# A change to a kernel

A Trainium2 kernel in raw Bass. Each change is traced through the code before it is run; then its result is given, and at the end why.

## The inputs

From the reference program:

~~~python
D_MODEL = 1024
BATCH = 1
SEQ = 1024
DEPTH = 1
CHUNK = 64
Q_BLOCK = 128
MEM_LEN = 256
EPS = 1e-6
MLA_HEADS = 4
MLA_Q_RANK = 256
MLA_KV_RANK = 128
MLA_NOPE = 64
MLA_ROPE = 32
MLA_V = 128
ROPE_THETA = 10000.0
FOX_HEADS = 4
FOX_DIM = 64
CHK_HEADS = 4
CHK_DIM = 64
CHK_LEFT = 8
BAND = (CHK_LEFT + 1) * CHUNK
REL_MAX = 128
REL_SIZE = (CHUNK - 1) + REL_MAX + 1
A_WIDTH = MLA_HEADS * MLA_V
B_WIDTH = FOX_HEADS * FOX_DIM
C_WIDTH = CHK_HEADS * CHK_DIM
MIX_WIDTH = A_WIDTH + B_WIDTH + C_WIDTH
IN_SIZES = (MLA_Q_RANK, MLA_KV_RANK, MLA_ROPE,
            B_WIDTH, B_WIDTH, B_WIDTH, FOX_HEADS,
            C_WIDTH, C_WIDTH, C_WIDTH)
IN_WIDTH = sum(IN_SIZES)
IN_SPLIT_POINTS = tuple(int(v) for v in np.cumsum(IN_SIZES)[:-1])
CROSS_HEADS = 4
CROSS_DIM = 128
CROSS_WIDTH = CROSS_HEADS * CROSS_DIM
FFN_HIDDEN = ((-(-(8 * D_MODEL) // 3) + 255) // 256) * 256
DEPTH_2 = 2
N_A = DEPTH_2 // 2
N_B = DEPTH_2 - N_A
EXPAND = 2
A_WIDTH_2 = EXPAND * D_MODEL
def setup_inputs(seed=0):
    out = dict(first_inputs(seed))
    for name, value in second_inputs(seed + 1).items():
        if name != "x":
            out[name + "_2"] = value
    return out
def setup_inputs(seed=0):
    import zlib
    import numpy as np
    out = dict(_drawn_inputs(seed))
    spreads = {}
    factors = {'norm_cross': 8.0,
     'norm_mem': 8.0,
     'norm_g_2': 4.283,
     'ada_b_2': 3.867,
     'a_scale_2': 3.146,
     'kv_norm_g_2': 8.0,
     'kv_ada_b_2': 8.0,
     'b_sinks_2': 50.548,
     'rel_bias_2': 3.385}
    for name, (base, spread) in spreads.items():
        noise = np.random.default_rng([zlib.crc32(name.encode()), seed]).standard_normal(out[name].shape)
        drawn = base * np.exp(spread * noise) if base else spread * noise
        out[name] = jnp.asarray(drawn.astype(out[name].dtype))
    for name, factor in factors.items():
        out[name] = (out[name] * factor).astype(out[name].dtype)
    return out
~~~

## The kernel

This version passes the check below. Parts that the changes do not touch are left out, as marked.

~~~python
from contextlib import ExitStack
import numpy as np
import concourse.bass as bass
from concourse import mybir
F32 = mybir.dt.float32
F32R = mybir.dt.float32r
BF16 = mybir.dt.bfloat16
ALU = mybir.AluOpType
ACT = mybir.ActivationFunctionType
AX = mybir.AxisListType
P = 128
D = 1024
T = 1024
NK = D // P
HALF = 512
QT = T // P
# ... lines 17 to 21 left out
HD = 64
# ... lines 23 to 29 left out
SWA_HEADS = 16
# ... lines 31 to 59 left out
C_ID, C_ONE, C_CNT, C_EPS = 0, P, 2 * P, 2 * P + 64
# ... lines 61 to 63 left out
def build(nc, dram, out):
    ctx = ExitStack()
    with ctx:
# ... lines 67 to 77 left out
        sink_row = sb("sink_row", [P, SWA_HEADS])
# ... lines 79 to 81 left out
        cact = sb("cact", [P, 8])
# ... lines 83 to 87 left out
        ident, ones = cf[:, C_ID:C_ID + P], cf[:, C_ONE:C_ONE + P]
# ... lines 89 to 98 left out
        h_hi, h_lo = sb("h_hi", [P, NK, T], F32R), sb("h_lo", [P, NK, T], F32R)
        mraw, kv_hi, kv_lo = shared([("mraw", [P, 6, T], F32), ("kv_hi", [P, T], F32R), ("kv_lo", [P, T], F32R)])
        swa_bias, p3, pt3 = shared([("swa_bias", [P, SWA_HEADS, 2 * P], F32), ("p3", [P, 4, 2 * P], F32),
# ... lines 102 to 129 left out
        (swa_q, swa_z, swa_k, swa_v, osb3, gtmp) = shared([
            ("swa_q", [P, NK, T], F32), ("swa_z", [P, NK, T], F32), ("swa_k", [P, 2, T], F32),
# ... lines 132 to 136 left out
        def bank(b, n=HALF, at=0):
            return ps[:, b * HALF + at:b * HALF + at + n]
        def pair(p):
            return ps[:, 2 * p * HALF:2 * (p + 1) * HALF]
        chk_vec_d = nc.dram_tensor("chk_vec_d", [HEADS, P, CHK_VEC], F32, kind="Internal").ap()
        swa_vec_d = nc.dram_tensor("swa_vec_d", [SWA_HEADS, P, SWA_VEC], F32, kind="Internal").ap()
# ... lines 143 to 146 left out
        strip_done = [sem(f"strip_done{q}") for q in range(2)]
# ... lines 148 to 174 left out
        kv_k, kv_vt, kv_turned, kv_v, bin_q, bin_z = (sem(n) for n in (
            "kv_k", "kv_vt", "kv_turned", "kv_v", "bin_q", "bin_z"))
# ... lines 177 to 180 left out
        def need(eng, semaphore, value):
            if not isinstance(value, int) or value > 0:
                eng.wait_ge(semaphore, value)
        def strip_split(eng, s, i=0, per=0):
            eng.wait_ge(split_ready[s % 2], s // 2 + 1 + (per // 2) * i)
        def strip_through(eng, s, i=0, per=0):
            eng.wait_ge(strip_done[s % 2], s // 2 + 1 + (per // 2) * i)
# ... lines 188 to 195 left out
        def norm_plan(src, nk, sq, sq_sum, rms, stat, which="a", width=T):
# ... lines 197 to 228 left out
        def norm_rstd_ready(eng, n):
            eng.wait_ge(n["sem"]["rstd"], n["done"] + 1)
        def split_plan(order, src, hi, lo, gain, shift=None, norm=None, tmp=None):
            p = dict(order=order, at={k: i for i, k in enumerate(order)}, src=src, hi=hi, lo=lo, gain=gain, shift=shift, norm=norm,
# ... lines 233 to 236 left out
        def split_high(act, p, k):
            i = p["at"][k]
            if p["norm"]:
                act.wait_ge(norm_scaled, p["scaled"] + i + 1)
                src = p["tmp"][:, i % 2, :]
                if p["shift"] is None:
                    ins = act.copy(p["hi"](k), src)
                else:
                    ins = act.activation(p["hi"](k), src, ACT.Identity, bias=p["shift"](k))
            else:
                ins = act.activation(p["hi"](k), p["src"](k), ACT.Copy, scale=p["gain"](k))
# ... lines 248 to 253 left out
        def split_low(dve, p, k):
            i = p["at"][k]
            dve.wait_ge(norm_hi, p["split"] + i + 1)
            hi = rows(p["hi"](k))
            if p["norm"]:
                dve.scalar_tensor_tensor(out=p["lo"](k), in0=p["tmp"][:, i % 2, :], scalar=p["shift"](k), in1=hi,
                                         op0=ALU.add, op1=ALU.subtract).then_inc(norm_lo, 1)
            else:
                dve.scalar_tensor_tensor(out=p["lo"](k), in0=p["src"](k), scalar=p["gain"](k), in1=hi,
# ... lines 263 to 269 left out
        def split_there(eng, p, k=None):
            eng.wait_ge(norm_lo, p["split"] + (len(p["order"]) if k is None else p["at"][k] + 1))
        x_tile = lambda k: xT[:, k, :]
        h_hi_tile, h_lo_tile = (lambda k: h_hi[:, k, :]), (lambda k: h_lo[:, k, :])
        in_order = list(range(NK))
# ... lines 275 to 297 left out
        sp_q = split_plan(in_order, x_tile, h_hi_tile, h_lo_tile, lambda k: gmod[:, 1, k:k + 1],
                          lambda k: adav[:, 24 + k:25 + k], n_kv, tmp5)
        def product(pe, acc, slot, pieces, width=T, before=None, free=None, start=True, stop=True):
            spans = [(a, min(a + HALF, width)) for a in range(0, width, HALF)]
            for j, (w, hi, lo) in enumerate(pieces):
                if before:
                    before(j)
                first, last = start and j == 0, stop and j == len(pieces) - 1
                w_hi, w_lo = split_hi[:, slot, w, :], split_lo[:, slot, w, :]
                for a, b in spans:
                    pe.matmul(acc[:, a:b], w_hi, hi[:, a:b], start=first, stop=False)
                    pe.matmul(acc[:, a:b], w_hi, lo[:, a:b], start=False, stop=False)
                for a, b in spans:
                    mm = pe.matmul(acc[:, a:b], w_lo, hi[:, a:b], start=False, stop=last)
                if free and j < len(pieces) - 1:
                    mm.then_inc(free, 1)
            return mm
        def product_values(pe, accs, slot, kk, hi, lo, first, last):
            w_hi = split_hi[:, slot, 4 * kk:4 * kk + 4, :].rearrange("p a n -> p (a n)")
            w_lo = split_lo[:, slot, 4 * kk:4 * kk + 4, :].rearrange("p a n -> p (a n)")
            for t, acc in enumerate(accs):
                tok = slice(t * P, (t + 1) * P)
                pe.matmul(acc, hi[:, tok], w_hi, start=first, stop=False)
                pe.matmul(acc, hi[:, tok], w_lo, start=False, stop=False)
                mm = pe.matmul(acc, lo[:, tok], w_hi, start=False, stop=last)
            return mm
        def h_pieces(order=range(NK)):
            return [(k, h_hi[:, k, :], h_lo[:, k, :]) for k in order]
        all_h = h_pieces()
        def as_split(pe, p):
            return lambda j: split_there(pe, p, p["order"][j])
        def attention_plan(name, units, per_group, ahead, probs, pt, finish):
# ... lines 330 to 339 left out
            a["slot"], a["before"], ends, at = {}, {}, [], 0
            for u, unit in enumerate(units):
# ... lines 342 to 345 left out
                a["before"][u] = gone[-1] if gone else None
# ... lines 347 to 367 left out
        def batch_copied(eng, a, b):
            kind, n, _ = a["batches"][b]
            if kind == "group":
                eng.wait_ge(a["o_mid"], n)
            else:
                eng.wait_ge(a["copied_" + kind], n)
        def unit_scores(a, u):
            return bank(a["slot"][u], a["units"][u]["n"])
# ... lines 376 to 378 left out
        def attention_pe(pe, a, ready=None):
            units, per = a["units"], a["per"]
            def scores(u):
                unit, old = units[u], a["before"][u]
# ... lines 383 to 386 left out
                elif old is not None:
                    pe.wait_ge(a["max_ready"], old + 1)
                at = unit_scores(a, u)
                for group in unit["scores"]:
                    for j, (q, k, lo, hi) in enumerate(group):
                        mm = pe.matmul(at[:, lo:hi], q, k, start=j == 0, stop=j == len(group) - 1)
                mm.then_inc(a["scored"], 1)
            def turn(u):
                pe.wait_ge(a["exp_done"], u + 1)
                probs = unit_probs(a, u)
                for b, w, b0, nb in a["of_unit"][u]:
                    if b >= 2:
                        batch_copied(pe, a, b - 2)
                    for j in range(nb):
                        mm = pe.transpose(bank(4 + b % 2, P, j * P), probs[:, (b0 + j) * P:(b0 + j + 1) * P], ident)
                    mm.then_inc(a["turned"], 1)
            def weigh(u):
                unit, g = units[u], u // per
                o = bank(6 + g % 2, unit["dv"], (u % per) * unit["dv"])
# ... lines 406 to 414 left out
            def turn_group(g):
# ... lines 416 to 419 left out
                for j in range(4):
                    mm = pe.transpose(bank(4 + b % 2, P, j * P), src[:, j * P:(j + 1) * P], ident)
# ... lines 422 to 431 left out
        def attention_dve(dve, a, link):
            units, per = a["units"], a["per"]
            def maximum(u):
                unit, old = units[u], a["before"][u]
# ... lines 436 to 451 left out
            def copy(u):
                for b, w, b0, nb in a["of_unit"][u]:
                    if a["batches"][b][0] == "dve":
                        dve.wait_ge(a["turned"], w + 1)
                        need(dve, a["weighted"], w - 3)
                        dve.tensor_copy(a["pt"][:, w % 4, 0:nb * P], bank(4 + b % 2, nb * P)).then_inc(a["copied_dve"], 1)
# ... lines 458 to 470 left out
            def normalise(g):
# ... lines 472 to 475 left out
                o = bank(6 + g % 2, per * dv).rearrange("p (h d) -> p h d", d=dv)
# ... lines 477 to 481 left out
            def finish_group(g):
                f = a["finish"]
                src = bank(4 + a["of_group"][g] % 2)
                dve.wait_ge(a["o_turned"], g + 1)
                turned = src.rearrange("p (f q) -> p f q", q=P)
                if f["gate"] is None:
                    dve.wait_ge(a["o_hi"], g + 1)
                    dve.tensor_tensor(f["lo"](g), turned, rows(f["hi"](g)), ALU.subtract).then_inc(a["o_mid"], 1)
                else:
                    need(dve, a["o_lo"], g)
                    dve.tensor_tensor(gtmp[:, :].rearrange("p (f q) -> p f q", q=P), turned, f["gate"](g), ALU.mult)\
                       .then_inc(a["o_mid"], 1)
            def split_gated(g):
                f = a["finish"]
                dve.wait_ge(a["o_hi"], g + 1)
                dve.tensor_tensor(f["lo"](g), gtmp[:, :].rearrange("p (f q) -> p f q", q=P), rows(f["hi"](g)),
                                  ALU.subtract).then_inc(a["o_lo"], 1)
            gated_outputs = a["finish"] and a["finish"]["gate"] is not None
            lag = a["lag"]
            for u in a["steps"]:
# ... lines 502 to 510 left out
                elif 0 <= u < len(units):
# ... lines 512 to 522 left out
        def attention_act(act, a):
            units, per = a["units"], a["per"]
            def exponential(u):
                unit, old = units[u], a["before"][u]
# ... lines 527 to 530 left out
                act.activation(p, unit_scores(a, u) if unit["bias"] is None else p, ACT.Exp,
                               bias=negmax[:, u:u + 1], accum_out=rowsum[:, u:u + 1]).then_inc(a["exp_done"], 1)
            def copy(u):
                for b, w, b0, nb in a["of_unit"][u]:
                    if a["batches"][b][0] == "act":
                        act.wait_ge(a["turned"], w + 1)
                        need(act, a["weighted"], w - 3)
                        act.copy(a["pt"][:, w % 4, 0:nb * P], bank(4 + b % 2, nb * P)).then_inc(a["copied_act"], 1)
            def sink(g):
                u0, u1 = g * per, (g + 1) * per
                act.wait_ge(a["sink_arg"], g + 1)
                act.activation(rowmax[:, u0:u1], rinv[:, u0:u1], ACT.Exp).then_inc(a["sink_exp"], 1)
            def finish_group(g):
                f = a["finish"]
                if f["gate"] is None:
                    act.wait_ge(a["o_turned"], g + 1)
                    src = bank(4 + a["of_group"][g] % 2).rearrange("p (f q) -> p f q", q=P)
# ... lines 548 to 550 left out
                act.copy(f["hi"](g), src).then_inc(a["o_hi"], 1)
# ... lines 552 to 562 left out
        def key_banks(n):
            return [(lo, min(lo + HALF, n)) for lo in range(0, n, HALF)]
# ... lines 565 to 567 left out
        for t in range(QT):
            q_tok = slice(t * P, (t + 1) * P)
            for h in range(HEADS):
                n = (t + 1) * P
                sc = [[(mla_q[0:96, h, q_tok], mla_k[0:96, h, lo:hi], lo, hi)] for lo, hi in key_banks(n)]
                sc[-1].append((ident_bf, chunk_mask, t * P, n))
                mix_units.append(unit(sc, n, [mla_v[:, kb, h * P:(h + 1) * P] for kb in range(t + 1)]))
        for t in range(QT):
            q_tok = slice(t * P, (t + 1) * P)
            for h in range(HEADS):
                n = (t + 1) * P
                r = slice(HD * (h % 2), HD * (h % 2) + HD)
                f = slice(32 * h, 32 * h + 32)
                sc = [[(fox_q[r, h // 2, q_tok], fox_k[r, h // 2, lo:hi], lo, hi),
                       (aug_q[f, q_tok], aug_k[f, lo:hi], lo, hi)] for lo, hi in key_banks(n)]
                sc[-1].append((ident_bf, causal_mask, t * P, n))
                mix_units.append(unit(sc, n, [vbc[:, kb, h * HD:(h + 1) * HD] for kb in range(t + 1)]))
        for t in range(QT):
            q_tok = slice(t * P, (t + 1) * P)
            first = max(0, t - 4)
            for h in range(HEADS):
                r = slice(HD * (h % 2), HD * (h % 2) + HD)
                n = (t + 1 - first) * P
                sc = [[(chk_q[r, h // 2, q_tok], chk_k[r, h // 2, first * P + lo:first * P + hi], lo, hi)]
                      for lo, hi in key_banks(n)]
                mix_units.append(unit(sc, n, [vbc[:, kb, 256 + h * HD:256 + (h + 1) * HD] for kb in range(first, t + 1)],
                                      bias=chk_bias[:, h, CHK_SPAN - n:CHK_SPAN]))
        cross_units = []
        for t in range(QT):
# ... lines 597 to 604 stand in the diff
                r = slice(HD * (h % 2), HD * (h % 2) + HD)
                kv = h // 8
                swa_units.append(unit(
                    [[(swa_q[r, h // 2, t * P:(t + 1) * P], swa_k[r, kv, first * P:(t + 1) * P], 0, n)]], n,
                    [swa_v[:, kb, kv * HD:(kv + 1) * HD] for kb in range(first, t + 1)],
                    bias=swa_bias[:, h, 2 * P - n:2 * P], sink=sinks[:, h:h + 1], sink_index=h // 8 * 8))
        mix_columns = ((0, 512), (512, 768), (768, 1024))
        att_mix = attention_plan("mix", mix_units, HEADS, 2, p1, pt1, None)
        att_mix["dst"] = lambda g: ytok[:, g % QT, mix_columns[g // QT][0]:mix_columns[g // QT][1]]
        def mixed_square(act, g):
            a, b = mix_columns[g // QT]
            act.wait_ge(att_mix["normed"], g + 1)
            need(act, y_sq, g - 1)
            act.activation(sq[:, (g % 2) * HALF:(g % 2) * HALF + b - a], ytok[:, g % QT, a:b], ACT.Square,
                           accum_out=ystat[:, 0, g:g + 1]).then_inc(y_sq, 1)
        def mixed_root(act, p0, p1):
            a, b = mix_columns[p0]
            act.wait_ge(y_sq, QT * p1)
            act.activation(ystat[:, 1, QT * p0:QT * p1], ystat[:, 0, QT * p0:QT * p1], ACT.Sqrt, bias=eps,
                           scale=1.0 / (b - a)).then_inc(y_rms, 1)
        def mixed_inverse(dve, p0, p1):
            dve.wait_ge(y_rms, 2 if p0 else 1)
            dve.reciprocal(ystat[:, 2, QT * p0:QT * p1], ystat[:, 1, QT * p0:QT * p1]).then_inc(y_inv, 1)
            dve.wait_ge(y_inv, 2 if p0 else 1)
        def mixed_scale(dve, part, t):
            a, b = mix_columns[part]
            g = QT * part + t
            dve.tensor_scalar(ytok[:, t, a:b], ytok[:, t, a:b], ystat[:, 2, g:g + 1], None, ALU.mult).then_inc(y_scaled, 1)
        def mixed_act(act, g):
            mixed_square(act, g)
            if g == 2 * QT - 3:
                mixed_root(act, 0, 1)
        def mixed_dve(dve, g):
            if g == 2 * QT - 1:
                mixed_inverse(dve, 0, 1)
            if g >= 2 * QT:
                mixed_scale(dve, 0, g - 2 * QT)
        att_mix["after_act"], att_mix["after_dve"] = mixed_act, mixed_dve
# ... lines 643 to 653 stand in the diff
        swa_one = vflat[0:33, 2 * CHK_VEC:2 * CHK_VEC + SWA_VEC]
        at = 2 * CHK_VEC + SWA_VEC
        chk_vec = vflat[0:HEADS, at:at + CHK_VEC]
        swa_vec = vflat[0:SWA_HEADS, at + CHK_VEC:at + CHK_VEC + SWA_VEC]
        at += CHK_VEC + SWA_VEC
        chk_tab = [vflat[:, at:at + HEADS], vflat[0:REL_SIZE - P, at + HEADS:at + 2 * HEADS]]
        swa_tab = vflat[0:33, at + 2 * HEADS:at + 2 * HEADS + SWA_HEADS]
        assert at + 2 * HEADS + SWA_HEADS <= QT * HALF
        block = ctx.enter_context(nc.Block())
        @block.sync
        def _(sp):
            def load_strip(s, i=0, per=0):
                if not (isinstance(i, int) and s + per * i < 2):
                    strip_split(sp, s - 2, i, per)
                src = dram["strips"][s + per * i] if isinstance(i, int) else \
                    dram["strips"][bass.ds(i * per + s, 1)].rearrange("a p n -> p (a n)")
                sp.dma_start(raw[:, s % 2, :], src).then_inc(raw_loaded[s % 2], 16)
            def load_ada(i, k):
                need(sp, ada_summed, 8 * i + (k - 2 if k >= 3 else (-1, 0, -2)[k]))
                src = dram["ada"][i * 8 + k] if isinstance(i, int) else \
                    dram["ada"][bass.ds(i * 8 + k, 1)].rearrange("a p n -> p (a n)")
                sp.dma_start(ada_raw[:, k % 3, :], src).then_inc(ada_loaded[k % 3], 16)
            sp.dma_start(cols[:, :], dram["cols"]).then_inc(consts_in, 16)
            sp.dma_start(cf[:, :], dram["cf"]).then_inc(consts_in, 16)
            sp.dma_start(mem_raw[:, :, :], dram["memT"]).then_inc(mem_in, 16)
# ... lines 679 to 683 left out
            sp.dma_start(sinks, dram["sinks"].to_broadcast([P, SWA_HEADS])).then_inc(late_in, 16)
# ... lines 685 to 711 left out
        def _(pool):
            def split(r, i=0):
                pool.wait_ge(raw_loaded[r], 16 * i + 16)
                need(pool, strip_done[r], i)
                hi = split_hi[:, r, :, :].rearrange("p a n -> p (a n)")
                lo = split_lo[:, r, :, :].rearrange("p a n -> p (a n)")
                pool.tensor_tensor(hi, raw[:, r, :], ones[:, 0:1].to_broadcast([P, D]), ALU.mult).then_inc(hi_split, 1)
                pool.wait_ge(hi_split, 2 * i + r + 1)
                pool.tensor_tensor(lo, raw[:, r, :], rows(hi), ALU.subtract).then_inc(split_ready[r], 1)
# ... lines 721 to 731 left out
        def _(pe):
            for j in range(4):
                s = S_MEMK + j
                strip_split(pe, s)
                product(pe, bank(j // 2, MEM, (j % 2) * MEM), s % 2,
                        [(k, mem_hi[:, k, :], mem_lo[:, k, :]) for k in range(NK)], MEM,
                        before=as_split(pe, sp_mem) if j == 0 else None).then_inc(strip_done[s % 2], 1)
                if j == 0:
                    pe.wait_ge(consts_in, 16 * 2)
                    pe.wait_ge(mem_sq, 3)
                    for k in range(4):
                        mm = pe.matmul(bank(6, MEM), ones, sq[:, k * MEM:(k + 1) * MEM], start=k == 0, stop=k == 3)
                    mm.then_inc(mem_summed, 1)
            pe.wait_ge(mem_rstd, 2)
            for t in range(2):
                mm = pe.transpose(bank(4, P, t * P), mem_raw[:, 0, t * P:(t + 1) * P], ident)
            mm.then_inc(rstd_turned, 1)
            for j in range(4):
                s = S_MEMV + j
                strip_split(pe, s)
                for kk in range(2):
                    k = 2 * j + kk
                    mm = product_values(pe, [bank(2), bank(3)], s % 2, kk, mem_hi[:, k, :], mem_lo[:, k, :], k == 0, k == NK - 1)
                mm.then_inc(strip_done[s % 2], 1)
# ... lines 756 to 760 left out
            for b, (lo, hi) in ((4, (0, HALF)), (5, (HALF, CHK_VEC))):
                for j in range(2):
                    pe.matmul(bank(b, hi - lo)[0:HEADS, :], chk_tab[j], chk_one[j][:, lo:hi], start=j == 0, stop=j == 1)
            pe.matmul(bank(0, SWA_VEC)[0:SWA_HEADS, :], swa_tab, swa_one, start=True, stop=True).then_inc(vec_summed, 1)
            norm_rstd_ready(pe, n_mix)
            for t in range(QT):
                mm = pe.transpose(bank(6 + t // 4, P, (t % 4) * P), rms[:, t * P:(t + 1) * P], ident)
# ... lines 768 to 771 left out
            for j in range(4):
                s = S_V + j
                strip_split(pe, s)
                for kk in range(2):
                    k = 2 * j + kk
                    mm = product_values(pe, [bank(t) for t in range(QT)], s % 2, kk, h_hi[:, k, :], h_lo[:, k, :],
                                        k == 0, k == NK - 1)
                mm.then_inc(strip_done[s % 2], 1)
            for j in range(12):
# ... lines 781 to 787 left out
                product(pe, pair(j % 2), s % 2, all_h).then_inc(strip_done[s % 2], 1)
# ... lines 789 to 794 left out
            for e in range(2):
                pe.wait_ge(feat_evac, 11 + e)
                product(pe, pair(e), S_UKV % 2, [(e, kv_hi[:, :], kv_lo[:, :])]).then_inc(ukv_k, 1)
            v_hi = split_hi[:, S_UKV % 2, 2:6, :].rearrange("p a n -> p (a n)")
            v_lo = split_lo[:, S_UKV % 2, 2:6, :].rearrange("p a n -> p (a n)")
            for t in range(QT):
                if t >= 4:
                    pe.wait_ge((ukv_act, ukv_dve)[t % 2], (t - 4) // 2 + 2)
                acc, tok = bank(4 + t % 4), slice(t * P, (t + 1) * P)
# ... lines 804 to 806 left out
                mm.then_inc(ukv_tile if t < QT - 1 else strip_done[S_UKV % 2], 1)
            strip_split(pe, S_UQ)
            split_there(pe, sp_cq)
            for h in range(HEADS):
# ... lines 811 to 815 left out
                mm = product(pe, pair(h % 2), S_UQ % 2, [(2 * h + k, q_hi[:, k, :], q_lo[:, k, :]) for k in range(2)])
                mm.then_inc(uq_tile if h < 3 else strip_done[S_UQ % 2], 1)
            def mix_ready(eng, u):
                if u == 0:
                    eng.wait_ge(ukv_act, 5)
                    eng.wait_ge(ukv_dve, 5)
                    eng.wait_ge(kr_copied, 4)
                    eng.wait_ge(uq_act, 4)
                    eng.wait_ge(uq_dve, 4)
                if u == QT * HEADS:
                    eng.wait_ge(aug_done, 16 * 6)
                if u == 2 * QT * HEADS:
                    eng.wait_ge(chk_ready, 2)
            attention_pe(pe, att_mix, mix_ready)
            def turn_mixed(f):
                pe.wait_ge(y_scaled, QT if f < 4 else 2 * QT if f < 6 else 3 * QT)
                for c in range(2):
                    j = 2 * f + c
                    need(pe, y_lo_done, j - 3)
                    for t in range(4):
                        mm = pe.transpose(bank(2 + j % 4, P, t * P), ytok[:, 4 * c + t, f * P:(f + 1) * P], ident)
# ... lines 837 to 842 left out
            for j in range(8):
# ... lines 844 to 846 left out
                product(pe, pair(j % 2), s % 2, all_h, before=mixed_tile if j == 0 else None,
                        free=h_free if j == 7 else None).then_inc(strip_done[s % 2], 1)
            for j in range(4):
# ... lines 850 to 855 left out
                product(pe, pair(j % 2), s % 2, all_h, before=as_split(pe, sp_cross) if j == 0 else None)\
                    .then_inc(strip_done[s % 2], 1)
                if j == 0:
                    norm_sum(pe, n_cross)
            def cross_ready(eng, u):
                if u == 0:
                    eng.wait_ge(cq_evac, 4)
            attention_pe(pe, att_cross, cross_ready)
            pe.wait_ge(att_cross["o_mid"], QT)
            for j in range(4):
                s = S_CO + j
                strip_split(pe, s)
                for e in range(2):
                    need(pe, co_res, 2 * j + e - 1)
                    mm = product(pe, pair(e), s % 2, [(4 * e + k, h_hi[:, k, :], h_lo[:, k, :]) for k in range(4)],
                                 free=h_free if j == 3 and e == 1 else None)
                    mm.then_inc(strip_done[s % 2] if e else co_tile, 1)
            def ffn_group(i, hid, first, ada):
                s0, per = (S_FFN, 0) if first else (S_FFN_FULL, FFN_STRIPS)
                g0, o0 = (0, 0) if first else (FFN_REST + HID * i, 8 + 8 * i)
                for j in range(hid):
# ... lines 877 to 881 left out
                    product(pe, pair(0), 0, h_pieces(cross_order) if first and j == 0 else all_h,
                            before=as_split(pe, sp_ffn) if first and j == 0 else None).then_inc(strip_done[0], 1)
# ... lines 884 to 890 left out
                    product(pe, pair(1), 1, all_h).then_inc(strip_done[1], 1)
                tiles = 8 // hid
                def down(o, ks):
                    if first and o < 2:
                        pe.wait_ge(n_ffn["sem"]["root"], n_ffn["done"] + 1)
                    elif 0 in ks:
                        pe.wait_ge(ffn_res, o0 + o - 1)
                    return product(pe, pair(2 + o % 2), (2 * hid + o // tiles) % 2,
                                   [(hid * (o % tiles) + k, act_hi[:, k, :], act_lo[:, k, :]) for k in ks],
                                   before=(lambda j: pe.wait_ge(ffn_lo, g0 + ks[j] + 1)) if o == 0 else None,
                                   start=ks[0] == 0, stop=ks[-1] == hid - 1)
                every = list(range(hid))
                for o in range(8):
# ... lines 904 to 910 left out
                    elif o == 1:
# ... lines 912 to 914 left out
                    mm.then_inc(strip_done[st % 2] if o % tiles == tiles - 1 else ffn_tile, 1)
                    if ada and o == 6:
                        pe.wait_ge(ada_summed, 8 * i + 8)
                        pe.wait_ge(ffn_gate, g0 + hid)
                        for t in range(16):
                            ins = pe.matmul(bank(0, 1, t), ada_acc[:, t * P:(t + 1) * P], ones[:, 0:1], start=True, stop=True)
# ... lines 921 to 930 left out
            def pool_group(i):
                s0, per = S_POOL, POOL_STRIPS
                for j in range(4):
# ... lines 934 to 938 left out
                    elif j < 2:
# ... lines 940 to 942 left out
                    product(pe, pair(j % 2), j % 2, all_h, before=as_split(pe, sp_pool) if begin else None)\
                        .then_inc(strip_done[j % 2], 1)
                for half in range(2):
                    for e in range(2):
# ... lines 947 to 952 left out
                        product(pe, pair(e), st % 2, all_h).then_inc(strip_done[st % 2], 1)
                    st = 6 + 3 * half
                    strip_split(pe, s0 + st, i, per)
                    for e in range(2):
                        pe.wait_ge(pool_sz, 4 * i + 2 * half + e + 1)
                        if half == 0 and e == 0:
                            pe.wait_ge(pool_plo, 4 * i + 4)
                        mm = product(pe, pair(e), st % 2, [(4 * e + k, p_hi[:, k, :], p_lo[:, k, :]) for k in range(4)])
                        mm.then_inc(strip_done[st % 2] if e else pool_tile, 1)
                for o in range(8):
                    st = 10 + o // 2
                    if o % 2 == 0:
                        strip_split(pe, s0 + st, i, per)
                    if o < 2:
                        pe.wait_ge(pool_g, 4 * i + 3 + o)
                    else:
                        pe.wait_ge(pool_res, 8 * i + o - 1)
                    mm = product(pe, pair(o % 2), st % 2,
                                 [(4 * (o % 2) + k, y_hi[:, k, :], y_lo[:, k, :]) for k in range(4)],
                                 before=(lambda k: pe.wait_ge(pool_ylo, 4 * i + k + 1)) if o == 0 else None)
                    mm.then_inc(strip_done[st % 2] if o % 2 else pool_tile, 1)
            pool_group(0)
            with pe.Fori(1, POOL_GROUPS) as i:
                pool_group(i)
            norm_sum(pe, n_kv)
            pe.wait_ge(pool_res, 8 * POOL_GROUPS)
            for e in range(2):
                strip_split(pe, S_KV + e)
                product(pe, pair(2 + e), (S_KV + e) % 2, all_h, before=None if e else as_split(pe, sp_kv),
                        free=h_free if e else None).then_inc(strip_done[(S_KV + e) % 2], 1)
            for j in range(16):
# ... lines 984 to 992 stand in the diff
                    for t in range(QT):
# ... lines 994 to 1003 stand in the diff
            for j in range(8):
                s = S_BOUT + j
                strip_split(pe, s)
                need(pe, bout_res, j - 1)
                product(pe, pair(j % 2), s % 2, all_h).then_inc(strip_done[s % 2], 1)
            norm_sum(pe, n_fin)
        @block.scalar
        def _(act):
            chain = [0]
            def link(ins):
                chain[0] += 1
                ins.then_inc(act_chain, 1)
                act.wait_ge(act_chain, chain[0])
            act.wait_ge(consts_in, 16 * 2)
            act.wait_ge(mem_in, 16)
            for k in range(NK):
                split_high(act, sp_mem, k)
            for c in range(2):
                act.activation((sq, sq_sum)[c][:, :], mem_raw[:, 4 * c:4 * c + 4, :].rearrange("p k m -> p (k m)"), ACT.Square)\
                   .then_inc(mem_sq, 1)
            act.wait_ge(mem_summed, 1)
            split_there(act, sp_mem)
            act.activation(mem_raw[:, 0, :], bank(6, MEM), ACT.Sqrt, bias=eps, scale=1.0 / D).then_inc(mem_rstd, 1)
            for k in range(NK):
# ... lines 1028 to 1031 left out
            act.copy(tok_rstd[:, 0:2], bank(4, 2 * P).rearrange("p (t c) -> p t c", c=P)[:, :, 0]).then_inc(rstd_cols, 1)
# ... lines 1033 to 1035 left out
            for m in range(2):
                act.activation(mem_v[:, m, :], bank(2 + m), ACT.Copy, scale=tok_rstd[:, m:m + 1]).then_inc(memv_evac, 1)
            act.wait_ge(vec_summed, 1)
            act.copy(chk_vec[:, 0:HALF], bank(4)[0:HEADS, :]).then_inc(vec_copied, 1)
            act.copy(chk_vec[:, HALF:CHK_VEC], bank(5, CHK_VEC - HALF)[0:HEADS, :]).then_inc(vec_copied, 1)
            act.copy(swa_vec, bank(0, SWA_VEC)[0:SWA_HEADS, :]).then_inc(vec_copied, 1)
# ... lines 1042 to 1045 left out
            act.dma_start(swa_vec_d, swa_vec.unsqueeze(1).to_broadcast([SWA_HEADS, P, SWA_VEC])).then_inc(vec_out, 16)
# ... lines 1047 to 1054 left out
            for t in range(0, QT, 2):
                act.activation(vbc[:, t, :], bank(t), ACT.Copy, scale=tok_rstd[:, 2 + t:3 + t]).then_inc(v_evac[0], 1)
# ... lines 1057 to 1065 left out
            link(act.activation(mraw[0:HEADS, 5, :], mraw[0:HEADS, 4, :], ACT.Exp))
# ... lines 1067 to 1086 left out
            for t in range(0, QT, 2):
                act.wait_ge(ukv_tile, t + 1)
                act.copy(mla_v[:, t, :], bank(4 + t % 4)).then_inc(ukv_act, 1)
            for h in range(HEADS):
# ... lines 1091 to 1094 left out
                act.mul(mla_q[0:NOPE, h, :], pair(h % 2)[0:NOPE, :], (NOPE + ROPE) ** -0.5).then_inc(uq_act, 1)
            attention_act(act, att_mix)
            for f in range(NK):
                if f == 2:
                    mixed_root(act, 1, 3)
                for c in range(2):
                    j = 2 * f + c
                    act.wait_ge(y_turned, j + 1)
                    act.activation(h_hi[:, f, c * HALF:(c + 1) * HALF], bank(2 + j % 4), ACT.Copy, scale=col("outn", f)).then_inc(y_hi_done, 1)
# ... lines 1104 to 1119 left out
            act.activation(cact[:, :], col("c", 0, 8), ACT.Silu).then_inc(cact_ready, 1)
# ... lines 1121 to 1135 left out
            def ffn_group(i, hid, first):
                g0 = 0 if first else FFN_REST + HID * i
                for j in range(hid):
                    act.wait_ge(ffn_gate, g0 + j + 1)
                    act.activation(gated[:, j % 2, :], gated[:, j % 2, :], ACT.Silu).then_inc(ffn_silu, 1)
# ... lines 1141 to 1159 left out
            for g in range(POOL_GROUPS):
# ... lines 1161 to 1166 left out
                for half in range(2):
                    for e in range(2):
# ... lines 1169 to 1171 left out
                        act.activation(sz[:, e, :], pair(e), ACT.Silu).then_inc(pool_sz, 1)
                    for e in range(2):
                        t = 2 * half + e
                        act.wait_ge(pool_g, 4 * g + t + 1)
                        act.copy(y_hi[:, t, :], (pool_a, pool_b)[e][:, 16:]).then_inc(pool_yhi, 1)
            for k in range(NK):
                act.wait_ge(pool_res, 8 * (POOL_GROUPS - 1) + k + 1)
                norm_square(act, n_kv, k)
            norm_root(act, n_kv)
            for k in range(NK):
                split_high(act, sp_kv, k)
            for k in range(NK):
                if k < NK - 1:
                    act.wait_ge(h_free, NK - 1 + 3 + k + 1)
                else:
                    strip_through(act, S_KV + 1)
                split_high(act, sp_q, k)
            split_there(act, sp_q)
            act.dma_start(x_spill_d, xT[:, :, :].rearrange("p k t -> p (k t)")).then_inc(x_spilled, 16)
            strip_through(act, S_KV)
            for kv in range(2):
                for e in range(2):
                    act.copy(swa_k[HD * e:HD * e + HD, kv, :], pair(2)[HD * kv:HD * kv + HD, :]).then_inc(kv_k, 1)
            act.wait_ge(x_spilled, 16)
            act.dma_start(swa_bias[:, :, :], bass.AP(swa_vec_d.tensor, P - 1, [[SWA_VEC - 1, P], [P * SWA_VEC, SWA_HEADS], [1, 2 * P]]))\
# ... lines 1197 to 1206 stand in the diff
            for k in range(NK):
                act.wait_ge(bout_res, k + 1)
                norm_square(act, n_fin, k)
                act.activation(out_sb[:, k, :], xT[:, k, :], ACT.Copy, scale=col("final2", k)).then_inc(out_scaled, 1)
            norm_root(act, n_fin)
            for i in range(NK - len(POOL_OUT)):
                act.wait_ge(out_dve, i + 1)
                act.dma_start(out[:, i, :], out_sb[:, i, :]).then_inc(out_done, 16)
            for i, k in enumerate(POOL_OUT):
                act.wait_ge(out_pool, i + 1)
                act.dma_start(out[:, k, :], out_sb[:, k, :]).then_inc(out_done, 16)
            act.wait_ge(out_done, 16 * NK)
        @block.vector
        def _(dve):
            chain = [0]
            def link(ins):
                chain[0] += 1
                ins.then_inc(dve_chain, 1)
                dve.wait_ge(dve_chain, chain[0])
            dve.wait_ge(consts_in, 16 * 2)
            dve.wait_ge(mem_in, 16)
            for k in range(NK):
                split_low(dve, sp_mem, k)
            dve.wait_ge(mem_sq, 2)
# ... lines 1231 to 1238 left out
            for j in range(2):
                strip_through(dve, S_MEMK + 2 * j + 1)
                dve.tensor_tensor(mem_k[:, 2 * j:2 * j + 2, :], bank(j).rearrange("p (h m) -> p h m", m=MEM),
# ... lines 1242 to 1246 left out
            for t in range(1, QT, 2):
                dve.tensor_scalar(vbc[:, t, :], bank(t), tok_rstd[:, 2 + t:3 + t], None, ALU.mult).then_inc(v_evac[1], 1)
# ... lines 1249 to 1282 left out
            for j in range(8):
                dstf, factor = ((fox_q, HD ** -0.5), (fox_k, 1.0), (chk_q, HD ** -0.5), (chk_k, 1.0))[j // 2]
# ... lines 1285 to 1300 left out
            for t in range(1, QT, 2):
# ... lines 1302 to 1305 left out
                dve.tensor_copy(mla_v[:, t, :], bank(4 + t % 4)).then_inc(ukv_dve, 1)
# ... lines 1307 to 1318 left out
            for f in range(NK):
# ... lines 1320 to 1324 left out
                for c in range(2):
                    j = 2 * f + c
                    dve.wait_ge(y_hi_done, j + 1)
                    dve.scalar_tensor_tensor(out=h_lo[:, f, c * HALF:(c + 1) * HALF], in0=bank(2 + j % 4), scalar=col("outn", f),
                                             in1=rows(h_hi[:, f, c * HALF:(c + 1) * HALF]), op0=ALU.mult, op1=ALU.subtract)\
# ... lines 1330 to 1368 left out
            def ada_add(i, k):
                r = k % 3
                dve.wait_ge(ada_loaded[r], 16 * ((3, 3, 2)[r] * i + k // 3 + 1))
                if k == 0:
                    dve.tensor_scalar(ada_acc[:, :], ada_raw[:, r, :], cact[:, 0:1], None, ALU.mult).then_inc(ada_summed, 1)
                else:
                    dve.wait_ge(ada_summed, 8 * i + k)
                    dve.scalar_tensor_tensor(out=ada_acc[:, :], in0=ada_raw[:, r, :], scalar=cact[:, k:k + 1],
                                             in1=ada_acc[:, :], op0=ALU.mult, op1=ALU.add).then_inc(ada_summed, 1)
            def ffn_group(i, hid, first, ada, end=False):
# ... lines 1379 to 1395 left out
                for o in range(8):
# ... lines 1397 to 1405 left out
                    if ada and o == 6:
                        dve.wait_ge(ada_cols, i + 1)
                        dve.tensor_tensor(adav[:, bass.ds(i * 16, 16)], bank(0, 16), cols[:, bass.ds(i * 16 + COLS["adab"], 16)], ALU.add)\
# ... lines 1409 to 1458 left out
                            strip_through(dve, s0 + 6 + 3 * half)
                        dve.wait_ge(pool_sz, 4 * g + t + 1)
                        if e == 0:
                            dve.wait_ge(pool_ylo if half else pool_plo, 4 * g + (2 if half else 4))
                        dve.scalar_tensor_tensor(out=(pool_a, pool_b)[e][:, 16:], in0=pair(e), scalar=col("ascale", 4 * g + t),
                                                 in1=sz[:, e, :], op0=ALU.mult, op1=ALU.mult).then_inc(pool_g, 1)
                    for e in range(2):
                        t = 2 * half + e
                        dve.wait_ge(pool_yhi, 4 * g + t + 1)
                        dve.tensor_tensor(y_lo[:, t, :], (pool_a, pool_b)[e][:, 16:], rows(y_hi[:, t, :]), ALU.subtract)\
                           .then_inc(pool_ylo, 1)
                for o in range(8):
                    if o % 2 == 0:
                        dve.wait_ge(pool_tile, 6 * g + 2 + o // 2 + 1)
                    else:
                        strip_through(dve, s0 + 10 + o // 2)
                    need(dve, pool_res, 8 * g + o - 7)
                    dve.scalar_tensor_tensor(out=xT[:, o, :], in0=pair(o % 2), scalar=adav[:, 16 + o:17 + o],
                                             in1=xT[:, o, :], op0=ALU.mult, op1=ALU.add).then_inc(pool_res, 1)
                    for k in late_tiles(o) if g == POOL_GROUPS - 1 else ():
                        norm_add(dve, n_kv, k)
            norm_add(dve, n_kv, NK - 1)
            norm_inverse(dve, n_kv)
            norm_rstd_ready(dve, n_kv)
            split_scaled(dve, sp_kv)
            split_scaled(dve, sp_q)
            strip_through(dve, S_KV + 1)
            dve.tensor_copy(swa_z[:, 0, :], pair(3)).then_inc(kv_vt, 1)
            dve.wait_ge(kv_turned, 1)
            dve.tensor_copy(swa_v[:, :, :].rearrange("p t n -> p (t n)"), pair(3)).then_inc(kv_v, 1)
            dve.wait_ge(swa_in, 16)
            dve.wait_ge(late_in, 16 * 2)
            attention_dve(dve, att_swa, link)
            for j in range(8):
                strip_through(dve, S_BOUT + j)
                if j == 0:
                    dve.wait_ge(x_again, 16)
                dve.scalar_tensor_tensor(out=xT[:, j, :], in0=pair(j % 2), scalar=adav[:, 40 + j:41 + j],
                                         in1=xT[:, j, :], op0=ALU.mult, op1=ALU.add).then_inc(bout_res, 1)
                for k in late_tiles(j):
                    norm_add(dve, n_fin, k)
            norm_add(dve, n_fin, NK - 1)
            norm_inverse(dve, n_fin)
            norm_rstd_ready(dve, n_fin)
            dve.wait_ge(out_scaled, NK)
            for k in range(NK - len(POOL_OUT)):
                dve.tensor_tensor(out_sb[:, k, :], out_sb[:, k, :], rms5[:, :], ALU.mult).then_inc(out_dve, 1)
def _strip_tiles(w, tiles, k0, nk):
    parts = [w[(k0 + k) * P:(k0 + k + 1) * P, t * P:(t + 1) * P] for t in tiles for k in range(nk)]
    parts += [np.zeros((P, P), w.dtype)] * (8 - len(parts))
    return np.stack(parts, 1).reshape(P, 8 * P)
def _strip_rows(w, k0):
    return np.concatenate([w[k0 * P:(k0 + 1) * P], w[(k0 + 1) * P:(k0 + 2) * P]], 1)
def _strips(v):
    out = []
    w_ckv = v["w_ckv"][0]
    out += [_strip_tiles(w_ckv, [t], 0, 8) for t in range(4)]
# ... lines 1516 to 1523 left out
    feats = np.concatenate([c_q, c_kv, misc, fq, fk, cq, ck], 1)
    out += [_strip_tiles(feats, [t], 0, 8) for t in range(12)]
    uq = v["w_uq"][0].reshape(256, HEADS, 96)
    uq = np.concatenate([uq, uq[:, :, 80:96], uq[:, :, 64:80]], 2).reshape(256, HEADS * P)
    ukv = v["w_ukv"][0].reshape(P, HEADS, NOPE + MLA_DV)
    ukv = np.concatenate([ukv[:, :, :NOPE].reshape(P, 256), ukv[:, :, NOPE:].reshape(P, 512)], 1)
    out += [_strip_tiles(ukv, range(6), 0, 1)]
    out += [_strip_tiles(uq, range(4), 0, 2)]
    out += [_strip_tiles(v["w_o"][0], [t], 0, 8) for t in range(8)]
    out += [_strip_tiles(v["w_cq"][0], [t], 0, 8) for t in range(4)]
    out += [_strip_tiles(v["w_co"][0], [2 * t, 2 * t + 1], 0, 4) for t in range(4)]
    gu, down = v["w_gu"][0], v["w_down"][0]
    for k0 in [0] + list(range(FFN_REST, FFN_TILES, HID)):
        hid = HID if k0 else FFN_REST
        for t in range(k0, k0 + hid):
            out += [_strip_tiles(gu, [t], 0, 8), _strip_tiles(gu, [FFN_TILES + t], 0, 8)]
        n = 8 // hid
        out += [_strip_tiles(down, range(n * o, n * o + n), k0, hid) for o in range(hid)]
    a_in, a_out = v["a_w_in_2"][0], v["a_w_out_2"][0]
    for g in range(POOL_GROUPS):
        wg = v["a_w_group_2"][0, g]
        u = [_strip_tiles(a_in, [4 * g + j], 0, 8) for j in range(4)]
        z = [_strip_tiles(a_in, [16 + 4 * g + j], 0, 8) for j in range(4)]
        gg = [_strip_tiles(wg, [2 * j, 2 * j + 1], 0, 4) for j in range(2)]
# ... lines 1548 to 1554 stand in the diff
def _columns(a):
    return np.asarray(a).reshape(-1, P).T
def _constants():
    cf = np.zeros((P, N_CF), np.float32)
    cf[:, C_ID:C_ID + P] = np.eye(P)
    cf[:, C_ONE:C_ONE + P] = 1.0
    t = np.arange(16)
    for g, w in enumerate(POOL_WINDOWS):
        cf[:, C_CNT + 16 * g:C_CNT + 16 * g + 16] = w / np.minimum(t + 1, w)
    cf[:, C_EPS] = EPS
    cf[:, C_EPS + 1] = EPS * EPS
    q, k = np.arange(P)[:, None], np.arange(P)[None, :]
    masks = [np.eye(P), np.where(k // CHUNK <= q // CHUNK, 0.0, NEG), np.where(k <= q, 0.0, NEG)]
    cb = np.concatenate(masks, 1).astype(mybir.dt.np(BF16))
    pos = np.arange(T, dtype=np.float32)
    inv = np.float32(10000.0) ** (-np.arange(0, ROPE, 2, dtype=np.float32) / np.float32(ROPE))
    ang = pos[None, :] * inv[:, None]
    cos, sin = np.cos(ang), np.sin(ang)
    table = np.concatenate([cos, cos, -sin, sin], 0).astype(np.float32)
    rope = np.stack([table * np.float32((NOPE + ROPE) ** -0.5), table], 1)
    t = np.arange(CHK_VEC)
    rel = np.clip(CHK_SPAN - 1 - t, -(CHUNK - 1), P) + CHUNK - 1
    chk_one = (np.arange(REL_SIZE)[:, None] == rel[None, :]).astype(np.float32)
    dist = 2 * P - 1 - np.arange(SWA_VEC)
# ... lines 1579 to 1590 left out
def kernel(**inputs):
# ... lines 1592 to 1607 left out
    arrays["swa_tab"] = np.concatenate([v["rel_bias_2"], np.ones((1, SWA_HEADS), np.float32)], 0)
# ... lines 1609 to 1618 left out
~~~

## The check

Each version is built for the chip and then run in the instruction-level simulator with its race detector on. The run must end, and the outputs must be finite and agree with the reference within bounds. A version can fail by a data race, a semaphore race, a deadlock, NaN or inf, wrong values, a read of memory that it has not written, or a refusal by the build. The simulator fills memory that was never written with NaN and refuses most reads of bytes that still belong to an earlier tile.

## Change 1, to the kernel above

~~~diff
--- before.py
+++ after.py
@@ -597,8 +597,8 @@
             for h in range(HEADS):
                 cross_units.append(unit([[(cross_q[:, h, t * P:(t + 1) * P], mem_k[:, h, :], 0, MEM)]], MEM,
                                         [mem_v[:, kb, h * P:(h + 1) * P] for kb in range(2)]))
-        swa_units = []
-        for t in range(QT):
+        swa_units, swa_order = [], list(range(1, QT)) + [0]
+        for t in swa_order:
             first = max(0, t - 1)
             n = (t + 1 - first) * P
             for h in range(SWA_HEADS):
@@ -643,11 +643,12 @@
         att_cross = attention_plan("cross", cross_units, HEADS, 3, p2, pt2, dict(
             osb=lambda g: osb2[:, g % 2, :], depth=2, gate=None,
             hi=lambda g: h_hi[:, 0:4, g * P:(g + 1) * P], lo=lambda g: h_lo[:, 0:4, g * P:(g + 1) * P]))
+        def swa_place(tensor, g):
+            t = swa_order[g // 2]
+            return tensor[:, 4 * (g % 2):4 * (g % 2) + 4, t * P:(t + 1) * P]
         att_swa = attention_plan("swa", swa_units, 8, 3, p3, pt3, dict(
             osb=lambda g: osb3[:, :], depth=1,
-            gate=lambda g: swa_z[:, 4 * (g % 2):4 * (g % 2) + 4, (g // 2) * P:(g // 2 + 1) * P],
-            hi=lambda g: h_hi[:, 4 * (g % 2):4 * (g % 2) + 4, (g // 2) * P:(g // 2 + 1) * P],
-            lo=lambda g: h_lo[:, 4 * (g % 2):4 * (g % 2) + 4, (g // 2) * P:(g // 2 + 1) * P]))
+            gate=lambda g: swa_place(swa_z, g), hi=lambda g: swa_place(h_hi, g), lo=lambda g: swa_place(h_lo, g)))
         att_swa["sink_arg"], att_swa["sink_exp"] = sem("swa_sink_arg"), sem("swa_sink_exp")
         vflat = vbc[:, :, :].rearrange("p t n -> p (t n)")
         chk_one = [vflat[:, 0:CHK_VEC], vflat[0:REL_SIZE - P, CHK_VEC:2 * CHK_VEC]]
@@ -984,9 +985,9 @@
                 s = S_BIN + j
                 strip_split(pe, s)
                 if 2 <= j < 10:
-                    pe.wait_ge(bin_q, j - 1)
+                    pe.wait_ge(bin_z, j - 1)
                 elif j >= 10:
-                    pe.wait_ge(bin_z, j - 9)
+                    pe.wait_ge(bin_q, j - 9)
                 product(pe, pair(j % 2), s % 2, all_h, before=None if j else as_split(pe, sp_q)).then_inc(strip_done[s % 2], 1)
                 if j == 0:
                     pe.wait_ge(kv_vt, 1)
@@ -994,10 +995,10 @@
                         mm = pe.transpose(bank(6 + t // 4, P, (t % 4) * P), swa_z[:, 0, t * P:(t + 1) * P], ident)
                     mm.then_inc(kv_turned, 1)
             def swa_ready(eng, u):
+                if u < SWA_HEADS and u % 2 == 0:
+                    eng.wait_ge(bin_q, u // 2 + 1)
                 if u == 0:
-                    eng.wait_ge(bin_q, 8)
                     eng.wait_ge(kv_k, 4)
-                    eng.wait_ge(bin_z, 8)
                     eng.wait_ge(kv_v, 1)
             attention_pe(pe, att_swa, swa_ready)
             pe.wait_ge(att_swa["o_lo"], 2 * QT)
@@ -1197,10 +1198,12 @@
                .then_inc(swa_in, 16)
             for j in range(8):
                 strip_through(act, S_BIN + j)
-                act.mul(swa_q[:, j, :], pair(j % 2), HD ** -0.5).then_inc(bin_q, 1)
+                act.activation(swa_z[:, j, :], pair(j % 2), ACT.Silu).then_inc(bin_z, 1)
             for j in range(8):
                 strip_through(act, S_BIN + 8 + j)
-                act.activation(swa_z[:, j, :], pair(j % 2), ACT.Silu).then_inc(bin_z, 1)
+                act.mul(swa_q[:, j, :], pair(j % 2), HD ** -0.5).then_inc(bin_q, 1)
+                if j == 0:
+                    act.activation(cact[:, :], cact[:, :], ACT.Exp)
             attention_act(act, att_swa)
             act.wait_ge(att_swa["o_lo"], 2 * QT)
             act.dma_start(xT[:, :, :].rearrange("p k t -> p (k t)"), x_spill_d).then_inc(x_again, 16)
@@ -1548,7 +1551,7 @@
         out += u + z[0:2] + gg[0:1] + z[2:4] + gg[1:2]
         out += [_strip_tiles(a_out, [2 * o, 2 * o + 1], 4 * g, 4) for o in range(4)]
     out += [_strip_tiles(v["w_kv_2"], [t], 0, 8) for t in range(2)]
-    out += [_strip_tiles(v["b_w_in_2"][0], [t], 0, 8) for t in range(16)]
+    out += [_strip_tiles(v["b_w_in_2"][0], [t], 0, 8) for t in list(range(8, 16)) + list(range(8))]
     out += [_strip_tiles(v["b_w_out_2"][0], [t], 0, 8) for t in range(8)]
     assert len(out) == N_STRIPS
     return np.stack(out)
~~~

### Trace

1. Hunks in order.
   - `swa_order` is 1..7 then 0, so the unit list has 112 units with n=256 (t=1..7), then 16 with n=128 (t=0).
   - `swa_place` maps group g to `swa_order[g // 2]` for `swa_z`, `h_hi` and `h_lo`.
   - In the PE loop over 16 `S_BIN` strips, j=2..9 wait on `bin_z` and j=10..15 wait on `bin_q`. The products go to `pair(j % 2)`, banks 0-3.
   - `swa_ready` waits `bin_q >= u // 2 + 1` for even u below 16. The waits `bin_q 8` and `bin_z 8` at u=0 go.
   - ACT writes `swa_z[:, j, :]` from strips 0..7 and `swa_q[:, j, :]` from strips 8..15. An Exp is added in place on `cact`.
   - The host strip list puts tiles 8..15 first, then 0..7.

2. Do the strips match the consumers? Before, tiles 0..7 were q and 8..15 were z. After, strips 0..7 carry tiles 8..15, and ACT sends them through Silu to `swa_z`. Strips 8..15 carry 0..7, scaled by `HD ** -0.5` into `swa_q`. The count is still 16, so the `N_STRIPS` assertion holds.

3. Does the new token order keep unit and destination together? Each t gives 16 heads, two groups of 8. Group 0 is t=1, heads 0-7; group 1 is t=1, heads 8-15; group 7 is `swa_order[3]`=4, heads 8-15; group 15 is `swa_order[7]`=0. `swa_place` yields tiles `4*(g%2)` to +4 and tokens of the same t. For t=1, first=0, n=256, and the bias slice is 0:256; for t=0, n=128, and the slice is 128:256. `sink_index` depends on h only. The indices agree. The slot search in `attention_plan` is partly left out; the mix list already gives it units of changing n.

4. PE product waits. Products j=2 and j=3 reuse pairs 0 and 1 and wait `bin_z >= 1` and `2`, the evacuations of j=0 and j=1. j=9 waits `bin_z >= 8`, the evacuation of j=7. j=10 waits `bin_q >= 1`, the evacuation of j=8. j=15 waits `bin_q >= 6`, the evacuation of j=13. Among the products, each pair is free when rewritten.

5. What else uses `swa_z` around strip 0? The DVE stages V there: `dve.tensor_copy(swa_z[:, 0, :], pair(3)).then_inc(kv_vt, 1)`. PE, after product j=0, does `pe.wait_ge(kv_vt, 1)` and then eight transposes of `swa_z[:, 0, t * P:(t + 1) * P]` into banks 6 and 7, ending in `kv_turned`.
   - Old code: the first ACT write of `swa_z[:, 0, :]` waited for strip `S_BIN + 8`. Its increment comes from a PE product issued after those transposes, and matmuls complete in program order, so the reads were finished.
   - New code: at j=0 ACT does `strip_through(act, S_BIN)` and then `act.activation(swa_z[:, 0, :], pair(0), ACT.Silu)`. That strip's increment sits on product j=0, which comes before `pe.wait_ge(kv_vt, 1)` and the transposes.
   - Does an earlier ACT wait cover it? The printed ACT lines before the loop wait, among others, for `strip_through(act, S_KV)`, `x_spilled` and the strips. None waits on `kv_turned`, `kv_vt` or `kv_v`.

   So ACT's write of `swa_z[:, 0, :]` and PE's read of it both follow product j=0 with no edge between them. The DVE write that sets `kv_vt` is not ordered with the ACT write either: product j=0 does not wait for it.

6. Consequence of step 5: Silu(z) columns may be transposed into `swa_v` in place of V, or V may overwrite z tile 0. Both would give finite wrong values, but the unordered pair of accesses comes earlier than any output comparison.

7. Do the first scores reuse pairs 0 and 1 too early? `unit_scores` is `bank(a["slot"][u], n)`. Banks 4 and 5 take turns and 6 and 7 take weighted sums, so score slots lie in 0-3. At u=0 PE waits `bin_q >= 1`, `kv_k >= 4` and `kv_v >= 1`. Because product j=15 already waited `bin_q >= 6`, the first of these adds nothing. Bank 0 or 1 still holds strip 14's result until ACT gives `bin_q` 7; banks 2 and 3 hold strip 15's result until `bin_q` 8.
   - With `ahead` 3, early units such as u=2 need only `bin_q >= 2`, so they can write before ACT reads `pair(1)` for j=15.
   - Old code waited for all `bin_z 8` at u=0, which covered every evacuation. The removed wait has no replacement until u=14, where `bin_q >= 8` appears.

   `kv_v` comes from a DVE copy early in the loop and carries no ordering for strips 14 and 15. The early units have no old slot user, so `max_ready` would not help. This is a second unordered pair, a PSUM write against an ACT read in the same bank. The lines that compute slots and call `ready` are left out, but every bank from 0 to 3 belongs to one of the two pairs.

8. Is data availability right at scores? Unit u at t=1 has h=u and reads `swa_q[:, u // 2, :]`, which needs `bin_q >= u // 2 + 1`; odd u inherits the even wait. `swa_z` is read by the DVE gate after `o_turned`, behind Exp units that ACT issues after its Silu work. All `bin_z` values were also waited by PE at j=9, before any scores. Both close.

9. The added `act.activation(cact[:, :], cact[:, :], ACT.Exp)`: `cact` is a [P, 8] SBUF buffer written by the Silu with `cact_ready`, and last read by `ada_add` in the FFN. PE waits `ada_summed` 8*i+8 there, and the pool and KV products follow, so ACT's strip waits order those reads before this write. No later printed line reads `cact`. It is legal for ScalarE and looks like an early table switch.

10. Weighing: the ACT write of `swa_z[:, 0, :]` against PE's transposes is unordered on every schedule and is met first, at `S_BIN + 0`. The score writes into banks 0-3 are a further race about fifteen strips later. No new wait forms a cycle, no operand is illegal, and the indices agree. The forecast is that the race detector reports a data race on the staged V in `swa_z`.

Verdict before the run: it fails with a data race (chance of passing: 3 in 100).

### Result

The version failed with a data race.

~~~text
RaceCondition: Single-core race (core 0)
WRITE(swa_z) without proper synchronization with prior op READ(swa_z) which is PE instruction #9195, but this WRITE is only synchronized with PE instructions through #9191.
Prior Instruction I-7578 :  PE Matmult out=[dt.float32@ps_set+3456:[[4096, 128], [1, 128]]] in=[dt.float32@cf_set:[[322, 128], [1, 128]], dt.float32@swa_z_set+384:[[8192, 128], [1, 128]]] start_tensor_calc=True stop_tensor_calc=True is_transpose=True tile_size=(128, 128) tile_position=(0, 0) 
Current Instruction I-11239 : ACT Activation wait:S[strip_done0]>=84 out=[dt.float32@swa_z_set:[[8192, 128], [1, 1024]]] in=[dt.float32@ps_set:[[4096, 128], [1, 1024]], 0, 1, 0] func=ActivationFunctionType.Silu  update:S[bin_z]++1
~~~

## Trying a fix

Step 5's race: ACT I-11239, Silu into `swa_z`, waits `strip_done0` 84 and covers PE through #9191; PE #9195 (I-7578) is the transpose reading column 384. ACT needs `kv_turned`. Step 7's bank race is mended too: `bin_q` 8 before any score.

~~~diff
--- before.py
+++ after.py
@@ -996,7 +996,6 @@
                     mm.then_inc(kv_turned, 1)
             def swa_ready(eng, u):
-                if u < SWA_HEADS and u % 2 == 0:
-                    eng.wait_ge(bin_q, u // 2 + 1)
                 if u == 0:
+                    eng.wait_ge(bin_q, 8)
                     eng.wait_ge(kv_k, 4)
                     eng.wait_ge(kv_v, 1)
@@ -1199,4 +1198,6 @@
             for j in range(8):
                 strip_through(act, S_BIN + j)
+                if j == 0:
+                    act.wait_ge(kv_turned, 1)
                 act.activation(swa_z[:, j, :], pair(j % 2), ACT.Silu).then_inc(bin_z, 1)
             for j in range(8):
~~~

`kv_turned` rises after all eight transposes, and they follow the DVE staging, so both earlier accesses precede the Silu. PE reaches them without any `bin_z`, so no cycle forms. `bin_q` 8 puts the reads of pairs 0 and 1 before every score, and `bin_z` 8 was awaited at j=9. The remaining risk is the left-out slot and batch code under the new token order, which likely copes because the mixed list also varies n. Chance of passing: 86 in 100.

The patched version passed the check.

The run confirms that the patched version passes; it was not run on a chip. The `kv_turned` wait cures the reported race. The `bin_q` 8 wait was not tested alone, and the slot lines behind it are left out. It gives up the change's staggered start: no score can overlap the last two evacuations of q. Another place to mend the reported race is PE, by issuing the transposes before product j=0 (not run).

## Why change 1 failed

Engines run in parallel and only semaphores order them, and unsynced access to the same memory is a real hazard; the Trainium skill's architecture overview states this. A strip's increment therefore covers PE work up to its own product, not the transposes issued after it. Before the change, the first ACT write of `swa_z` waited for strip `S_BIN + 8`, whose product follows the transposes. A chip could lose V or z data too (not run).

The trace in hindsight. The forecast before the run of change 1 was right. Step 5 decided it.

Step 7's second race, scores against the ACT reads of strips 14 and 15, was not reported; the result shows one race only. Its slot lines are left out, so it stays likely. Step 7 was wrong that nothing replaces the removed wait until u=14: `turn(0)` waits for `exp_done` 1, and ACT issues its first Exp unit after all the q evacuations. Only the scores that PE issues before that turn are exposed, which with `ahead` 3 are the first few; the lines that order scores and turns are left out. The patched version closes it with `bin_q` 8 at u=0, but no run had the first fault mended without that wait. Step 3's slot search also rested on left-out lines. The pass supports steps 2, 3 and 9 in the simulator only.

To carry over. When the order in which buffers are filled is swapped, look for temporary uses of their tiles and check that the new first write is still ordered, directly or through other waits, after every temporary read and write of the same bytes. Recheck too which accumulator evacuations a removed wait had covered.
